# Transformer block: two gated feed-forwards around fox, differential and memory attention

A Trainium2 kernel in Tile, and a series of changes to it. Each change is traced through the code, then its result is given.

A `Stream` loads weight tiles by DMA into three raw buffers and splits each half into a high and a low F32R part for the matmuls on TensorE. The block runs a gated feed-forward, a mix of fox, differential and memory attention with merge gates, and a second gated feed-forward, each adding its normed result to `x_sb`. Projections accumulate in four `mm` PSUM banks, while transposes, attention scores and outputs share two `tr` and two `s` banks. `Fillers` interleaves small attention and normalisation steps between projection pieces, running at most one step per call. Under `tc.manual_schedule()` instructions keep the order in which the code issues them on each engine, and semaphores generated from tile accesses order the engines among themselves, with PSUM tracked by bank.

## The inputs

The reference program's inputs, by name, type and shape:

~~~text
x: float32 [1, 256, 2048]
mem: float32 [1, 256, 2048]
ffn1_pre_g: float32 [1, 2048]
ffn1_w_gate: float32 [1, 2048, 5632]
ffn1_w_up: float32 [1, 2048, 5632]
ffn1_w_down: float32 [1, 5632, 2048]
ffn1_post_g: float32 [1, 2048]
mix_pre_g: float32 [1, 2048]
w_in: float32 [1, 2048, 5128]
fox_f_bias: float32 [1, 8]
diff_lambda_q1: float32 [1, 64]
diff_lambda_k1: float32 [1, 64]
diff_lambda_q2: float32 [1, 64]
diff_lambda_k2: float32 [1, 64]
diff_head_g: float32 [1, 128]
mem_norm_g: float32 [1, 2048]
w_mem_kv: float32 [1, 2048, 1024]
w_branch_fox: float32 [1, 1024, 2048]
w_branch_diff: float32 [1, 512, 2048]
w_branch_mem: float32 [1, 512, 2048]
w_merge_gate: float32 [1, 2048, 6144]
b_merge_gate: float32 [1, 6144]
w_out: float32 [1, 2048, 2048]
mix_post_g: float32 [1, 2048]
ffn2_pre_g: float32 [1, 2048]
ffn2_w_gate: float32 [1, 2048, 5632]
ffn2_w_up: float32 [1, 2048, 5632]
ffn2_w_down: float32 [1, 5632, 2048]
ffn2_post_g: float32 [1, 2048]
~~~

## The kernel

This version passes the check below.

~~~python
import math
from contextlib import ExitStack
import concourse.bass as bass
import concourse.tile as tile
from concourse import mybir
from concourse._compat import with_exitstack
F32 = mybir.dt.float32
F32R = mybir.dt.float32r
BF16 = mybir.dt.bfloat16
AF = mybir.ActivationFunctionType
ALU = mybir.AluOpType
AX = mybir.AxisListType
PSUM = bass.MemoryType.PSUM
P = 128
D = 2048
S = 256
KT = D // P
FF = 5632
FT = FF // P
NB = 428
EPS = 1e-6
LAM_INIT = 0.8 - 0.6 * math.exp(-0.3 * 0)
NEG = -1e30
C_G1, C_GM, C_GMEM, C_G2, C_B, C_HG = 0, 16, 32, 48, 64, 112
N_COLS = 113
class Stream:
    def __init__(self, nc, raw_pool, split_pool, n_raw, n_split):
        self.nc = nc
        self.raw_pool, self.split_pool = raw_pool, split_pool
        self.raw_bufs, self.split_bufs = n_raw, n_split
        self.aps, self.plan, self.left = [], [], []
        self.raw, self.split = {}, {}
        self.loaded = self.done = self.pos = self.used = 0
        self.extra_pool = None
    def add(self, name, *aps, extra=()):
        n = len(self.aps)
        self.aps += aps
        self.left += [2] * len(aps)
        for half in range(2):
            for i in range(len(aps)):
                self.plan.append((name, n + i, half, half in extra))
    def new_raw(self):
        t = self.raw_pool.tile([P, D], F32, tag="raw", name="raw")
        self.raw[self.loaded] = t
        self.loaded += 1
        return t, self.aps[self.loaded - 1]
    def load(self):
        first = next((i for i, n in enumerate(self.left) if n), len(self.aps))
        while self.loaded < min(first + self.raw_bufs, len(self.aps)):
            t, ap = self.new_raw()
            self.nc.sync.dma_start(out=t[:, :ap.shape[-1]], in_=ap)
    def ahead(self, most=8):
        for _ in range(most):
            if self.done == len(self.plan):
                break
            _, r, half, extra = self.plan[self.done]
            if extra:
                if self.extra_pool is None:
                    break
                pool, tag = self.extra_pool, "x"
            else:
                if sum(not p[3] for p in self.plan[self.used:self.done]) == self.split_bufs:
                    break
                pool, tag = self.split_pool, ""
            self.load()
            w = self.aps[r].shape[-1] // 2
            src = self.raw[r][:, half * w:(half + 1) * w]
            hi = pool.tile([P, D // 2], F32R, tag="hi" + tag, name="hi")
            lo = pool.tile([P, D // 2], F32R, tag="lo" + tag, name="lo")
            n = 2 if self.done == 0 else 1
            for i in range(n):
                o = slice(i * w // n, (i + 1) * w // n)
                self.nc.scalar.copy(out=hi[:, o], in_=src[:, o])
                self.nc.vector.tensor_tensor(out=lo[:, o], in0=src[:, o], in1=hi[:, o].bitcast(F32), op=ALU.subtract)
            self.split[self.done] = (hi, lo)
            self.left[r] -= 1
            if not self.left[r]:
                del self.raw[r]
            self.done += 1
        self.load()
    def take(self, name, n=1):
        j = self.pos
        assert all(p[0] == name for p in self.plan[j:j + n]), (self.plan[j], name)
        self.ahead()
        self.pos += n
        return [self.split.pop(i) for i in range(j, j + n)]
    def release(self, n=1):
        self.used += n
        assert self.used <= self.pos
@with_exitstack
def tile_block(ctx, tc, x, mem, f1gu, f1d, wqk, wv, wmkv, wgate, wbr, wout, f2gu, f2d,
               cols, rows, lamv, fbias, cf, cb, rope, out):
    nc = tc.nc
    pers = ctx.enter_context(tc.tile_pool(name="pers", bufs=1, side="left"))
    rawp = ctx.enter_context(tc.tile_pool(name="rawp", bufs=3, side="left"))
    splitp = ctx.enter_context(tc.tile_pool(name="splitp", bufs=4, side="left"))
    small = ctx.enter_context(tc.tile_pool(name="small", bufs=4, side="left"))
    mmp = ctx.enter_context(tc.tile_pool(name="mmp", bufs=4, space=PSUM))
    trp = ctx.enter_context(tc.tile_pool(name="trp", bufs=2, space=PSUM))
    sp = ctx.enter_context(tc.tile_pool(name="sp", bufs=2, space=PSUM))
    x_sb = pers.tile([P, 2, D], F32, name="x_sb")
    colt = pers.tile([P, N_COLS], F32, name="colt")
    ident = pers.tile([P, P], F32, name="ident")
    mhalf = pers.tile([P, 1], F32, name="mhalf")
    nc.vector.memset(mhalf, -0.5)
    nc.scalar.dma_start(out=ident, in_=cf[:, 0:P])
    nc.scalar.dma_start(out=colt, in_=cols)
    warm = small.tile([P, 1], F32, name="warm")
    nc.scalar.activation(out=warm, in_=mhalf, func=AF.Silu)
    st = Stream(nc, rawp, splitp, 3, 4)
    st.add("gu1", f1gu[0, 0], f1gu[1, 0])
    for m in range(1, FT):
        st.add("gate1", f1gu[0, m])
        st.add("up1", f1gu[1, m])
    for i in range(4 * 11):
        st.add("down1", f1d[i])
    for g in range(2):
        for n in range(2):
            for i in range(2):
                st.add("memkv", wmkv[4 * n + 2 * g + i])
    for i in range(24):
        st.add("v", wv[i])
    for i in range(20):
        st.add("qk", wqk[i])
    for m in range(KT):
        for b in range(3):
            st.add("gate", wgate[b * KT + m])
        st.add("br", wbr[m])
    for i in range(16):
        st.add("out", wout[i], extra={12: (1,), 13: (0, 1)}.get(i, ()))
    st.add("gu2", f2gu[0, 0], f2gu[1, 0])
    for m in range(1, FT):
        st.add("gate2", f2gu[0, m])
        st.add("up2", f2gu[1, m])
    for i in range(4 * 11):
        st.add("down2", f2d[i])
    class Fillers:
        def __init__(self, gap, most):
            self.gap, self.most, self.now, self.waiting, self.active = gap, most, 0, [], []
        def add(self, steps):
            self.waiting.append(list(steps))
        def __call__(self, drain=False):
            self.now += 1
            for u in self.active:
                if drain or self.now - u[0] >= self.gap:
                    u[1].pop(0)()
                    u[0] = self.now
                    if not u[1]:
                        self.active.remove(u)
                    return
            if self.waiting and len(self.active) < self.most:
                u = [self.now, self.waiting.pop(0)]
                u[1].pop(0)()
                if u[1]:
                    self.active.append(u)
        def left(self):
            return self.waiting or self.active
    fill = Fillers(3, 2)
    def mm_a(bank, w, kk, act, k, start, stop):
        hi, lo = w
        nc.tensor.matmul(bank, lhsT=hi[:, kk * P:(kk + 1) * P], rhs=act[:, k].rearrange("p s n -> p (s n)"),
                         start=start, stop=False)
        nc.tensor.matmul(bank[:, 0:S], lhsT=lo[:, kk * P:(kk + 1) * P], rhs=act[:, k, 0], start=False, stop=stop)
    def new_bank(name):
        return mmp.tile([P, 512], F32, tag="mm", name=name)
    def proj_a(name, act):
        bank = new_bank("mm_a")
        for half in range(2):
            w, = st.take(name)
            for kk in range(8):
                k = half * 8 + kk
                mm_a(bank, w, kk, act, k, k == 0, k == KT - 1)
            st.release()
            fill()
        return bank
    def proj_a2(name, act, inserts=()):
        banks = [new_bank("mm_a2") for _ in range(2)]
        inserts = dict(inserts)
        for half in range(2):
            ws = st.take(name, 2)
            for kk in range(8):
                k = half * 8 + kk
                inserts.get(k, lambda: None)()
                for i in range(2):
                    mm_a(banks[i], ws[i], kk, act, k, k == 0, k == KT - 1)
            st.release(2)
        return banks
    def mm_b(bank, piece, w, act, t, k0, start, stop):
        hi, lo = piece
        for kk in range(2):
            xh = act[:, k0 + kk, 0, t * P:(t + 1) * P]
            xl = act[:, k0 + kk, 1, t * P:(t + 1) * P]
            wh = hi[:, kk * w:(kk + 1) * w]
            wl = lo[:, kk * w:(kk + 1) * w]
            o = bank[:, 0:w]
            nc.tensor.matmul(o, lhsT=xh, rhs=wh, start=start and kk == 0, stop=False)
            nc.tensor.matmul(o, lhsT=xh, rhs=wl, start=False, stop=False)
            nc.tensor.matmul(o, lhsT=xl, rhs=wh, start=False, stop=stop and kk == 1)
    def proj_b(name, act, nk, w, banks=None, start=True, stop=True, lag=0, first_done=None, inserts=()):
        if banks is None:
            banks = [new_bank("mm_b") for _ in range(2)]
        pieces = nk // 2
        for i in range(pieces - lag):
            p, = st.take(name)
            for t in range(2):
                mm_b(banks[t], p, w, act, t, 2 * i, start and i == 0, stop and i == pieces - 1)
            st.release()
            fill()
        if lag:
            ws = st.take(name, lag)
            inserts = dict(inserts)
            for t in range(2):
                for j in range(lag):
                    i = pieces - lag + j
                    mm_b(banks[t], ws[j], w, act, t, 2 * i, start and i == 0, stop and i == pieces - 1)
                    if t == 1:
                        st.release()
                        inserts.get(j, lambda: None)()
                if t == 0:
                    first_done(banks[0])
        return banks
    def split_to(hi, lo, src, scale=None):
        if scale is None:
            nc.scalar.copy(out=hi, in_=src)
            nc.vector.tensor_tensor(out=lo, in0=src, in1=hi.bitcast(F32), op=ALU.subtract)
        else:
            nc.scalar.activation(out=hi, in_=src, func=AF.Copy, scale=scale)
            nc.vector.scalar_tensor_tensor(out=lo, in0=src, scalar=scale, in1=hi.bitcast(F32),
                                           op0=ALU.mult, op1=ALU.subtract)
    def rstd_of(acc, n, name, factor=1.0):
        f = factor ** -2
        ms = small.tile([P, 1], F32, tag="ms", name="ms_" + name)
        r = small.tile([P, 1], F32, tag="rstd", name="rstd_" + name, bufs=6)
        if acc.shape[-1] > 1:
            ssq = small.tile([P, 1], F32, tag="ssq", name="ssq_" + name)
            nc.vector.reduce_sum(out=ssq, in_=acc, axis=AX.X)
            acc = ssq
        nc.vector.tensor_scalar(out=ms, in0=acc, scalar1=f / n, scalar2=f * EPS, op0=ALU.mult, op1=ALU.add)
        nc.gpsimd.tensor_tensor(out=r, in0=ms, in1=mhalf, op=ALU.pow)
        return r
    def square_sum(acc, src):
        junk = small.tile([P, 512], BF16, tag="junk", name="junk", bufs=1)
        nc.scalar.activation(out=junk, in_=src, func=AF.Square, accum_out=acc)
    def chunk(src, t, c):
        return src[:, t, 512 * c:512 * (c + 1)]
    def token_rstd(src, t):
        acc = small.tile([P, 4], F32, tag="acc", name="acc")
        for c in range(4):
            square_sum(acc[:, c:c + 1], chunk(src, t, c))
        return rstd_of(acc, D, "tok")
    flip = [0]
    def transpose_to(dst, src, t, k0, gcol, pool):
        flip[0] ^= 1
        if flip[0]:
            tr = trp.tile([P, 4, P], F32, tag="tr", name="tr_h")
        else:
            tr = sp.tile([P, 4, P], F32, tag="s", name="tr_h2")
        tg = pool.tile([P, 4, P], F32, tag="tg", name="tg", bufs=2)
        for kk in range(4):
            nc.tensor.transpose(tr[:, kk], src[:, kk * P:(kk + 1) * P], ident)
        for kk in range(4):
            nc.scalar.activation(out=tg[:, kk], in_=tr[:, kk], func=AF.Copy, scale=colt[:, gcol + kk:gcol + kk + 1])
        hi = dst[:, k0:k0 + 4, 0, t * P:(t + 1) * P]
        lo = dst[:, k0:k0 + 4, 1, t * P:(t + 1) * P]
        nc.vector.tensor_copy(out=hi, in_=tg)
        nc.vector.tensor_tensor(out=lo, in0=tg, in1=hi.bitcast(F32), op=ALU.subtract)
    def chunk(src, t, c):
        return src[:, t, 512 * c:512 * (c + 1)]
    def token_rstd(src, t):
        acc = small.tile([P, 4], F32, tag="acc", name="acc")
        for c in range(4):
            square_sum(acc[:, c:c + 1], chunk(src, t, c))
        return rstd_of(acc, D, "tok")
    def row_of(rs, pool):
        tr = trp.tile([P, 512], F32, tag="tr", name="tr_row")
        for t in range(2):
            nc.tensor.matmul(tr[:, t * P:(t + 1) * P], lhsT=rs[t].to_broadcast([P, P]), rhs=ident,
                             start=True, stop=True)
        row = pool.tile([P, S], F32, name="rrow")
        nc.scalar.copy(out=row, in_=tr[:, 0:S])
        return row
    class PostProj:
        def __init__(self, name, act, nk, row, pool, factor):
            self.name, self.act, self.nk, self.row, self.pool, self.factor = name, act, nk, row, pool, factor
            self.fg = pool.tile([P, 2, D], F32, name="fg")
            self.acc = [small.tile([P, 4], F32, tag="acc", name="accp") for _ in range(2)]
            self.r = [None, None]
            self.g = {}
            self.load_g(0)
        def load_g(self, n):
            if n < 4:
                self.g[n] = self.pool.tile([P, 512], F32, tag="g", name="g_row", bufs=1)
                nc.scalar.dma_start(out=self.g[n], in_=rows[self.row:self.row + 1, 512 * n:512 * (n + 1)]
                                    .partition_broadcast(P)[:, 0])
        def gain(self, n, t, bank):
            nc.vector.tensor_tensor(out=chunk(self.fg, t, n), in0=bank, in1=self.g[n], op=ALU.mult)
        def evac(self, n, t, bank):
            self.gain(n, t, bank)
            square_sum(self.acc[t][:, n:n + 1], bank)
        def body(self):
            for n in range(3):
                banks = proj_b(self.name, self.act, self.nk, 512)
                for t in range(2):
                    self.evac(n, t, banks[t])
                self.load_g(n + 1)
        def last(self, **kw):
            return proj_b(self.name, self.act, self.nk, 512, **kw)
        def scale(self, t, bank):
            square_sum(self.acc[t][:, 3:4], bank)
            self.r[t] = rstd_of(self.acc[t], D, "post", self.factor)
            self.gain(3, t, bank)
        def update(self, t, c):
            xs = chunk(x_sb, t, c)
            nc.vector.scalar_tensor_tensor(out=xs, in0=chunk(self.fg, t, c), scalar=self.r[t], in1=xs,
                                           op0=ALU.mult, op1=ALU.add)
    def lr_sum(dst, bank, tmp_pool, scale=1.0):
        left = tmp_pool.tile([P, S], F32, tag="left", name="left", bufs=2)
        nc.scalar.activation(out=left, in_=bank[:, 0:S], func=AF.Copy, scale=scale)
        if scale == 1.0:
            nc.vector.tensor_tensor(out=dst, in0=bank[:, S:2 * S], in1=left, op=ALU.add)
        else:
            nc.vector.scalar_tensor_tensor(out=dst, in0=bank[:, S:2 * S], scalar=scale, in1=left,
                                           op0=ALU.mult, op1=ALU.add)
    def times_row(dst, row):
        if row is not None:
            nc.vector.tensor_tensor(out=dst, in0=dst, in1=row, op=ALU.mult)
    def ffn_up(idx, hT, stats, setup, inserts=()):
        first = []
        for m in range(FT):
            bu = None
            if m == 0:
                bg, bu = proj_a2(f"gu{idx}", hT, inserts)
                stats()
                first.append(proj_a(f"gate{idx}", hT))
                row, tp, gh = setup()
            else:
                bg = first.pop() if first else proj_a(f"gate{idx}", hT)
            ga = tp.tile([P, S], F32, tag="ga", name="ga", bufs=1)
            lr_sum(ga, bg, tp)
            times_row(ga, row)
            sg = tp.tile([P, S], F32, tag="sg", name="sg", bufs=1)
            nc.scalar.activation(out=sg, in_=ga, func=AF.Silu)
            times_row(sg, row)
            if bu is None:
                bu = proj_a(f"up{idx}", hT)
            up = tp.tile([P, S], F32, tag="ga", name="up", bufs=1)
            lr_sum(up, bu, tp)
            nc.vector.tensor_tensor(out=up, in0=sg, in1=up, op=ALU.mult)
            split_to(gh[:, m, 0], gh[:, m, 1], up)
        return gh
    ya_stack, yb_stack = ExitStack(), ExitStack()
    h1_stack, g1_stack = ExitStack(), ExitStack()
    hpool = h1_stack.enter_context(tc.tile_pool(name="hT1", bufs=1, side="left", reuse_waits="tile"))
    tp1 = h1_stack.enter_context(tc.tile_pool(name="ft1", bufs=1, side="left", reuse_waits="tile"))
    gp1 = g1_stack.enter_context(tc.tile_pool(name="gh1", bufs=1, side="right", reuse_waits="tile"))
    hT1 = hpool.tile([P, KT, 2, S], F32R, name="hT1")
    gh1 = gp1.tile([P, FT, 2, S], F32R, name="gh1")
    def load_x(c):
        for t in range(2):
            nc.sync.dma_start(out=chunk(x_sb, t, c), in_=x[t * P:(t + 1) * P, 512 * c:512 * (c + 1)])
    (rg, ag), (ru, au) = st.new_raw(), st.new_raw()
    load_x(0)
    nc.sync.dma_start(out=rg[:, 0:1024], in_=ag[:, 0:1024])
    nc.sync.dma_start(out=ru[:, 0:1024], in_=au[:, 0:1024])
    for c in range(1, 4):
        load_x(c)
    nc.sync.dma_start(out=rg[:, 1024:2048], in_=ag[:, 1024:2048])
    nc.sync.dma_start(out=ru[:, 1024:2048], in_=au[:, 1024:2048])
    def x_in(c):
        for t in range(2):
            transpose_to(hT1, chunk(x_sb, t, c), t, 4 * c, C_G1 + 4 * c, tp1)
    x_in(0)
    st.ahead(2)
    xr = []
    ffn_up(1, hT1, lambda: xr.extend(token_rstd(x_sb, t) for t in range(2)), lambda: (row_of(xr, hpool), tp1, gh1),
           {2: lambda: x_in(1), 6: lambda: x_in(2), 10: lambda: x_in(3)})
    h1_stack.close()
    yap = ya_stack.enter_context(tc.tile_pool(name="yap", bufs=1, side="left", reuse_waits="tile"))
    fg_stack = ExitStack()
    fgp = fg_stack.enter_context(tc.tile_pool(name="fg1", bufs=1, side="left", reuse_waits="tile"))
    mha = yap.tile([P, 8, 2, S], F32R, tag="y", name="mha")
    macc = [small.tile([P, 4], F32, name=f"macc{t}", bufs=1) for t in range(2)]
    order = [(c, t) for c in range(4) for t in range(2)]
    mem_c = {}
    def mem_load(i):
        if i < 8:
            c, t = order[i]
            mem_c[i] = fgp.tile([P, 512], F32, tag="mc", name="mem_c", bufs=2)
            nc.scalar.dma_start(out=mem_c[i], in_=mem[t * P:(t + 1) * P, 512 * c:512 * (c + 1)])
    def mem_turn(i, dst):
        c, t = order[i]
        m = mem_c.pop(i)
        transpose_to(dst, m, t, 4 * (c % 2), C_GMEM + 4 * c, fgp)
        square_sum(macc[t][:, c:c + 1], m)
        mem_load(i + 2)
    post1 = PostProj("down1", gh1, FT, 0, fgp, 0.5)
    mem_load(0)
    mem_load(1)
    for i in range(4):
        fill.add([lambda: None] * 2 + [lambda i=i: mem_turn(i, mha)])
    post1.body()
    banks = post1.last()
    for t in range(2):
        post1.scale(t, banks[t])
    g1_stack.close()
    mix = ExitStack()
    h2_stack = ExitStack()
    h2p = h2_stack.enter_context(tc.tile_pool(name="h2p", bufs=1, side="right", reuse_waits="tile"))
    ybp = yb_stack.enter_context(tc.tile_pool(name="ybp", bufs=1, side="right", reuse_waits="tile"))
    h2T = h2p.tile([P, KT, 2, S], F32R, tag="h", name="h2T")
    mhb = ybp.tile([P, 8, 2, S], F32R, tag="y", name="mhb")
    hr, mr = [], []
    def x1_update(i):
        if i < 8:
            post1.update(order[i][1], order[i][0])
    def x1_step(i):
        c, t = order[i]
        transpose_to(h2T, chunk(x_sb, t, c), t, 4 * c, C_GM + 4 * c, fgp)
        x1_update(i + 1)
    for i in range(4):
        fill.add([lambda i=i: (mem_turn(4 + i, mhb), x1_update(0) if i == 0 else None)])
        fill.add([lambda i=i: x1_step(i)])
    for i in range(4, 8):
        fill.add([lambda i=i: x1_step(i)])
    for t in range(2):
        fill.add([lambda t=t: hr.append(token_rstd(x_sb, t))])
    fill.add([lambda: mr.extend(rstd_of(macc[t], D, "mem") for t in range(2))])
    kv = []
    for n in range(2):
        kv.append(proj_b("memkv", mha, 8, 512, stop=False))
    for n in range(2):
        proj_b("memkv", mhb, 8, 512, banks=kv[n], start=False)
    while fill.left():
        fill(drain=True)
    fg_stack.close()
    zp = mix.enter_context(tc.tile_pool(name="zp", bufs=2, side="left", reuse_waits="tile"))
    at_stack = ExitStack()
    ap = at_stack.enter_context(tc.tile_pool(name="ap", bufs=1, side="right", reuse_waits="tile"))
    wk = at_stack.enter_context(tc.tile_pool(name="wk", bufs=2, side="right", reuse_waits="tile"))
    mem_k = ap.tile([P, 4, S], F32, name="mem_k")
    mem_v = ap.tile([P, 2, 512], F32, name="mem_v")
    mk = [wk.tile([P, 512], F32, tag="dqk", name="mk", bufs=4) for _ in range(2)]
    for t in range(2):
        nc.vector.tensor_scalar(out=mem_v[:, t], in0=kv[0][t], scalar1=mr[t], scalar2=None, op0=ALU.mult)
        nc.vector.tensor_scalar(out=mk[t], in0=kv[1][t], scalar1=mr[t], scalar2=None, op0=ALU.mult)
    def memk_transpose(hp):
        tr = trp.tile([P, 2, 2, P], F32, tag="tr", name="tr_mk")
        for hh in range(2):
            for t in range(2):
                o = (2 * hp + hh) * P
                nc.tensor.transpose(tr[:, hh, t], mk[t][:, o:o + P], ident)
        nc.scalar.copy(out=mem_k[:, 2 * hp:2 * hp + 2].rearrange("p h n -> p (h n)"),
                       in_=tr.rearrange("p h t n -> p (h t n)"))
    for hp in range(2):
        fill.add([lambda hp=hp: memk_transpose(hp)])
    vv = ap.tile([P, 2, 1536], F32, name="vv")
    zf = ap.tile([P, 2, 8], F32, name="zf")
    qkd = ap.tile([P, 8, S], F32, name="qkd")
    cbt = ap.tile([P, 3 * P + 16], BF16, name="cbt")
    nc.scalar.dma_start(out=cbt, in_=cb)
    identb = cbt[:, 0:P]
    m_fox = cbt[:, P:2 * P]
    m_diff = cbt[:, 2 * P:3 * P]
    sel = cbt[0:96, 3 * P:3 * P + 8]
    nsel = cbt[0:96, 3 * P + 8:3 * P + 16]
    ropet = ap.tile([P, 2, 2, 8], F32, name="ropet")
    nc.scalar.dma_start(out=ropet, in_=rope)
    lamw = wk.tile([P, 512], F32, tag="pt", name="lamw")
    lamt = lamw[:, 0:256].rearrange("p (a n) -> p a n", a=4)
    nc.scalar.dma_start(out=lamt, in_=lamv.partition_broadcast(P))
    fbt = ap.tile([P, 8], F32, name="fbt")
    nc.scalar.dma_start(out=fbt, in_=fbias.partition_broadcast(P)[:, 0])
    lam = ap.tile([P, 1], F32, name="lam")
    def lambda_of():
        lt = lamw[:, 256:384].rearrange("p (a n) -> p a n", a=2)
        ld = wk.tile([P, 2], F32, tag="ld", name="ld", bufs=1)
        le = wk.tile([P, 2], F32, tag="le", name="le", bufs=1)
        for i in range(2):
            nc.vector.tensor_tensor(out=lt[:, i], in0=lamt[:, 2 * i], in1=lamt[:, 2 * i + 1], op=ALU.mult)
        nc.vector.reduce_sum(out=ld, in_=lt, axis=AX.X)
        nc.scalar.activation(out=le, in_=ld, func=AF.Exp)
        nc.vector.tensor_tensor(out=lam, in0=le[:, 0:1], in1=le[:, 1:2], op=ALU.subtract)
        nc.vector.tensor_scalar(out=lam, in0=lam, scalar1=LAM_INIT, scalar2=None, op0=ALU.add)
    dqk = [wk.tile([P, 512], F32, tag="dqk", name="dqk", bufs=4) for _ in range(4)]
    segs = [(0, 512, lambda t, a, b: dqk[t][:, a:b]),
            (512, 1024, lambda t, a, b: dqk[2 + t][:, a:b]),
            (1024, 1536, lambda t, a, b: vv[:, t, 1024 + a:1024 + b]),
            (1536, 1544, lambda t, a, b: zf[:, t, a:b]),
            (1544, 2568, lambda t, a, b: vv[:, t, a:b])]
    def rope_apply(i):
        for t in range(2):
            v = dqk[2 * i + t].rearrange("p (g d) -> p g d", g=8)
            x1 = v[:, :, 0:8]
            x2 = v[:, :, 8:16]
            c = ropet[:, t, 0:1].to_broadcast([P, 8, 8])
            s = ropet[:, t, 1:2].to_broadcast([P, 8, 8])
            tw = wk.tile([P, 512], F32, tag="pt", name="rp")
            tm = [tw[:, 64 * j:64 * j + 64].rearrange("p (g d) -> p g d", g=8) for j in range(4)]
            for o, a, b in ((tm[0], x1, c), (tm[1], x2, s), (tm[2], x2, c), (tm[3], x1, s)):
                nc.vector.tensor_tensor(out=o, in0=a, in1=b, op=ALU.mult)
            nc.vector.tensor_tensor(out=x1, in0=tm[0], in1=tm[1], op=ALU.subtract)
            nc.vector.tensor_tensor(out=x2, in0=tm[2], in1=tm[3], op=ALU.add)
    def rope_transpose(i, hp):
        tr = trp.tile([P, 2, 2, P], F32, tag="tr", name="tr_d")
        for hh in range(2):
            for t in range(2):
                o = (2 * hp + hh) * P
                nc.tensor.transpose(tr[:, hh, t], dqk[2 * i + t][:, o:o + P], ident)
        dst = qkd[:, 4 * i + 2 * hp:4 * i + 2 * hp + 2].rearrange("p h n -> p (h n)")
        src = tr.rearrange("p h t n -> p (h t n)")
        if i == 0:
            nc.vector.tensor_scalar(out=dst, in0=src, scalar1=0.125, scalar2=None, op0=ALU.mult)
        else:
            nc.scalar.copy(out=dst, in_=src)
    f3 = ap.tile([96, S], BF16, name="f3")
    def forget_gate():
        d = {}
        def s1():
            utt = wk.tile([P, 512], F32, tag="pt", name="utt")
            nc.scalar.dma_start(out=utt, in_=cf[:, P:P + 2 * S])
            z = wk.tile([P, 2, 8], F32, tag="fz0", name="fz", bufs=1)
            a1 = wk.tile([P, 2, 8], F32, tag="fz1", name="fa", bufs=1)
            u = wk.tile([P, 2, 8], F32, tag="fz2", name="fu", bufs=1)
            w = wk.tile([P, 2, 8], F32, tag="fz3", name="fw", bufs=1)
            lw = wk.tile([P, 2, 8], F32, tag="fz4", name="flw", bufs=1)
            for t in range(2):
                nc.vector.tensor_tensor(out=z[:, t], in0=zf[:, t], in1=fbt, op=ALU.add)
            nc.vector.scalar_tensor_tensor(out=a1, in0=z, scalar=-1.0, in1=z, op0=ALU.mult, op1=ALU.max)
            nc.scalar.activation(out=u, in_=a1, func=AF.Exp, scale=-1.0)
            nc.vector.tensor_scalar(out=w, in0=u, scalar1=1.0, scalar2=None, op0=ALU.add)
            nc.scalar.activation(out=lw, in_=w, func=AF.Ln)
            nc.vector.scalar_tensor_tensor(out=u, in0=w, scalar=-1.0, in1=u, op0=ALU.add, op1=ALU.subtract)
            nc.vector.reciprocal(out=w, in_=w)
            nc.vector.tensor_tensor(out=u, in0=u, in1=w, op=ALU.mult)
            nc.vector.tensor_tensor(out=lw, in0=lw, in1=u, op=ALU.subtract)
            nc.vector.tensor_scalar(out=z, in0=z, scalar1=0.0, scalar2=None, op0=ALU.min)
            lf = wk.tile([P, 2, 96], F32, tag="lf", name="lf", bufs=1)
            nc.vector.memset(lf, 0.0)
            for r in range(3):
                nc.vector.tensor_tensor(out=lf[:, :, 32 * r:32 * r + 8], in0=z, in1=lw, op=ALU.subtract)
            d["ut"], d["lf"] = utt.rearrange("p (a n) -> p a n", a=2), lf
        def s2():
            ps = trp.tile([P, 512], F32, tag="tr", name="fps")
            for t in range(2):
                nc.tensor.matmul(ps[0:96, 0:S], lhsT=d["lf"][:, t], rhs=d["ut"][:, t], start=(t == 0), stop=(t == 1))
            ff = wk.tile([P, S], F32, tag="e", name="ff", bufs=6)[0:96]
            nc.vector.tensor_copy(out=ff, in_=ps[0:96, 0:S])
            pb = wk.tile([96, S], BF16, tag="fb", name="fb", bufs=1)
            for r in range(3):
                nc.vector.tensor_copy(out=pb, in_=ff)
                nc.vector.tensor_copy(out=f3[32 * r:32 * r + 32], in_=pb[32 * r:32 * r + 32])
                if r < 2:
                    nc.vector.tensor_tensor(out=ff, in0=ff, in1=pb, op=ALU.subtract)
        return [s1, s2]
    y_a = yap.tile([P, 8, 2, S], F32R, tag="y", name="y_a")
    y_b = ybp.tile([P, 8, 2, S], F32R, tag="y", name="y_b")
    def softmax_stats(s_ap, n, name, tag="e", bufs=6):
        nm = small.tile([P, 1], F32, tag="nm", name="nm_" + name)
        nc.vector.tensor_reduce(out=nm, in_=s_ap, axis=AX.X, op=ALU.max, negate=True)
        e = wk.tile([P, S], F32, tag=tag, name="e_" + name, bufs=bufs)
        sm = small.tile([P, 1], F32, tag="sm", name="sm_" + name)
        nc.scalar.activation(out=e[:, 0:n], in_=s_ap, func=AF.Exp, bias=nm, accum_out=sm)
        r = small.tile([P, 1], F32, tag="sr", name="sr_" + name)
        nc.vector.reciprocal(out=r, in_=sm)
        return e, r
    def softmax(s_ap, n, name):
        e, r = softmax_stats(s_ap, n, name)
        nc.vector.tensor_scalar(out=e[:, 0:n], in0=e[:, 0:n], scalar1=r, scalar2=None, op0=ALU.mult)
        return e
    def causal_pt(ps):
        tr = trp.tile([P, 3, P], F32, tag="tr", name="tr_p")
        nc.tensor.transpose(tr[:, 0], ps[0][:, 0:P], ident)
        nc.tensor.transpose(tr[:, 1], ps[1][:, 0:P], ident)
        nc.tensor.transpose(tr[:, 2], ps[1][:, P:S], ident)
        pt = wk.tile([P, 512], F32, tag="pt", name="pt")
        nc.vector.tensor_copy(out=pt[:, 0:3 * P], in_=tr.rearrange("p a n -> p (a n)"))
        return pt
    def fox_unit(h, q, k):
        d = {}
        def s1():
            s = sp.tile([P, 2, S], F32, tag="s", name="s_fox")
            d["e"] = []
            os = []
            for t in range(2):
                n = (t + 1) * P
                o = s[:, t, 0:n]
                os.append(o)
                nc.tensor.matmul(o, lhsT=q[:, t * P:(t + 1) * P], rhs=k[:, 0:n], start=True, stop=False)
                nc.tensor.matmul(o, lhsT=f3[:, t * P:(t + 1) * P], rhs=sel[:, h:h + 1].to_broadcast([96, n]),
                                 start=False, stop=False)
                nc.tensor.matmul(o, lhsT=nsel[:, h:h + 1].to_broadcast([96, P]), rhs=f3[:, 0:n],
                                 start=False, stop=False)
                nc.tensor.matmul(s[:, t, n - P:n], lhsT=identb, rhs=m_fox, start=False, stop=True)
            d["e"] = [softmax(os[t], (t + 1) * P, "f") for t in range(2)]
        def s2():
            d["pt"] = causal_pt(d["e"])
        def s3():
            o = trp.tile([P, 512], F32, tag="tr", name="o_fox")
            pt = d["pt"]
            nc.tensor.matmul(o[:, 0:S], lhsT=vv[:, 0, h * P:(h + 1) * P], rhs=pt[:, 0:S], start=True, stop=False)
            nc.tensor.matmul(o[:, P:S], lhsT=vv[:, 1, h * P:(h + 1) * P], rhs=pt[:, S:3 * P], start=False, stop=True)
            split_to(y_a[:, h, 0], y_a[:, h, 1], o[:, 0:S])
        return [s1, s2, s3]
    def diff_unit(h):
        d = {"p": []}
        def s1(m):
            s = sp.tile([P, 2, S], F32, tag="s", name="s_diff")
            for t in range(2):
                n = (t + 1) * P
                nc.tensor.matmul(s[:, t, 0:n], lhsT=qkd[64 * m:64 * m + 64, h, t * P:(t + 1) * P],
                                 rhs=qkd[64 * m:64 * m + 64, 4 + h, 0:n], start=True, stop=False)
                nc.tensor.matmul(s[:, t, n - P:n], lhsT=identb, rhs=m_diff, start=False, stop=True)
            for t in range(2):
                n = (t + 1) * P
                e, r = softmax_stats(s[:, t, 0:n], n, "d", "e1" if m else "e", 2 if m else 6)
                if m == 0:
                    nc.vector.tensor_scalar(out=e[:, 0:n], in0=e[:, 0:n], scalar1=r, scalar2=None, op0=ALU.mult)
                    d["p"].append(e)
                else:
                    p0 = d["p"][t][:, 0:n]
                    rl = small.tile([P, 1], F32, tag="rl", name="rl")
                    nc.vector.tensor_scalar(out=rl, in0=r, scalar1=lam, scalar2=-1.0, op0=ALU.mult, op1=ALU.mult)
                    nc.vector.scalar_tensor_tensor(out=p0, in0=e[:, 0:n], scalar=rl, in1=p0,
                                                   op0=ALU.mult, op1=ALU.add)
        def s2():
            d["pt"] = causal_pt(d["p"])
        def s3():
            o = trp.tile([P, 2, P], F32, tag="tr", name="o_diff")
            pt = d["pt"]
            v0 = vv[:, 0, 1024 + h * P:1024 + (h + 1) * P]
            v1 = vv[:, 1, 1024 + h * P:1024 + (h + 1) * P]
            nc.tensor.matmul(o[:, 0], lhsT=pt[:, 0:P], rhs=v0, start=True, stop=True)
            nc.tensor.matmul(o[:, 1], lhsT=pt[:, P:S], rhs=v0, start=True, stop=False)
            nc.tensor.matmul(o[:, 1], lhsT=pt[:, S:3 * P], rhs=v1, start=False, stop=True)
            yd = wk.tile([P, 2, P], F32, tag="yd", name="yd", bufs=2)
            for t in range(2):
                ssq = small.tile([P, 1], F32, tag="ssq", name="ssq")
                nc.scalar.activation(out=yd[:, t], in_=o[:, t], func=AF.Square, accum_out=ssq)
                r = rstd_of(ssq, P, "d")
                nc.vector.tensor_scalar(out=yd[:, t], in0=o[:, t], scalar1=r, scalar2=1.0 - LAM_INIT,
                                        op0=ALU.mult, op1=ALU.mult)
            d["yd"] = yd
        def s4():
            tr = trp.tile([P, 2, P], F32, tag="tr", name="tr_yd")
            for t in range(2):
                nc.tensor.transpose(tr[:, t], d["yd"][:, t], ident)
            split_to(y_b[:, h, 0], y_b[:, h, 1], tr.rearrange("p t n -> p (t n)"), scale=colt[:, C_HG:C_HG + 1])
        return [lambda: s1(0), lambda: s1(1), s2, s3, s4]
    def mem_unit(h, q):
        d = {}
        def s1():
            s = sp.tile([P, 2, S], F32, tag="s", name="s_mem")
            d["e"] = []
            for t in range(2):
                nc.tensor.matmul(s[:, t], lhsT=q[:, t * P:(t + 1) * P], rhs=mem_k[:, h], start=True, stop=True)
            d["e"] = [softmax(s[:, t], S, "m") for t in range(2)]
        def s2():
            tr = trp.tile([P, 2, 2, P], F32, tag="tr", name="tr_pm")
            for kb in range(2):
                for t in range(2):
                    nc.tensor.transpose(tr[:, kb, t], d["e"][t][:, kb * P:(kb + 1) * P], ident)
            pt = wk.tile([P, 512], F32, tag="pt", name="pt_m")
            nc.vector.tensor_copy(out=pt, in_=tr.rearrange("p a t n -> p (a t n)"))
            d["pt"] = pt
        def s3():
            o = trp.tile([P, 512], F32, tag="tr", name="o_mem")
            for kb in range(2):
                nc.tensor.matmul(o[:, 0:S], lhsT=mem_v[:, kb, h * P:(h + 1) * P], rhs=d["pt"][:, kb * S:(kb + 1) * S],
                                 start=(kb == 0), stop=(kb == 1))
            split_to(y_b[:, 4 + h, 0], y_b[:, 4 + h, 1], o[:, 0:S])
        return [s1, s2, s3]
    for n in range(6):
        banks = proj_b("v", h2T, KT, NB)
        if n == 0:
            hrow = row_of(hr, h2p)
        for a, b, dst in segs:
            lo_c, hi_c = max(a, n * NB), min(b, (n + 1) * NB)
            if lo_c < hi_c:
                for t in range(2):
                    o, i = dst(t, lo_c - a, hi_c - a), banks[t][:, lo_c - n * NB:hi_c - n * NB]
                    if t == 0:
                        nc.vector.tensor_scalar(out=o, in0=i, scalar1=hr[t], scalar2=None, op0=ALU.mult)
                    else:
                        nc.scalar.activation(out=o, in_=i, func=AF.Copy, scale=hr[t])
        if n == 0:
            fill.add([lambda_of])
        if n in (1, 2):
            fill.add([lambda i=n - 1: rope_apply(i), lambda i=n - 1: rope_transpose(i, 0),
                      lambda i=n - 1: rope_transpose(i, 1)])
        if n == 3:
            fill.most = 3
            fill.add(forget_gate())
            for h in range(4):
                fill.add(diff_unit(h))
    sc = 128.0 ** -0.5
    def head(name, scale=1.0):
        v = wk.tile([P, S], F32, tag="q", name=name, bufs=6)
        lr_sum(v, proj_a("qk", h2T), zp, scale=scale)
        times_row(v, hrow)
        return v
    for h in range(8):
        q = head("q", sc)
        fill.add(fox_unit(h, q, head("k")))
        if h % 2 == 1:
            fill.add(mem_unit(h // 2, head("mq", sc)))
    mg_stack = ExitStack()
    mT = None
    for m in range(KT):
        zs = []
        for b in range(3):
            z = zp.tile([P, S], F32, tag="z", name="z", bufs=4)
            lr_sum(z, proj_a("gate", h2T), zp)
            times_row(z, hrow)
            zs.append(z)
        if m == 0:
            while fill.left():
                fill(drain=True)
            at_stack.close()
            mgp = mg_stack.enter_context(tc.tile_pool(name="mgp", bufs=1, side="right", reuse_waits="tile"))
            mT = mgp.tile([P, KT, 2, S], F32R, name="mT")
        bb = [new_bank("mm_br") for _ in range(3)]
        lims = [(0, 8), (8, 12), (12, 16)]
        for half in range(2):
            w, = st.take("br")
            for kk in range(8):
                k = half * 8 + kk
                i = 0 if k < 8 else (1 if k < 12 else 2)
                mm_a(bb[i], w, kk, (y_a, y_b)[half], kk, k == lims[i][0], k == lims[i][1] - 1)
            st.release()
        acc = None
        for b in range(3):
            g = zs[b]
            c = C_B + b * KT + m
            nc.scalar.activation(out=g, in_=g, func=AF.Sigmoid, bias=colt[:, c:c + 1])
            br = zp.tile([P, S], F32, tag="br", name="br")
            lr_sum(br, bb[b], zp)
            nc.vector.tensor_tensor(out=g, in0=br, in1=g, op=ALU.mult)
            if acc is not None:
                nc.vector.tensor_tensor(out=g, in0=acc, in1=g, op=ALU.add)
            acc = g
        split_to(mT[:, m, 0], mT[:, m, 1], acc)
    mix.close()
    ya_stack.close()
    h3T = h2p.tile([P, KT, 2, S], F32R, tag="h", name="h3T")
    fg_stack = ExitStack()
    fgp = fg_stack.enter_context(tc.tile_pool(name="fgm", bufs=1, side="left", reuse_waits="tile"))
    st.extra_pool = fg_stack.enter_context(tc.tile_pool(name="xsplit", bufs=3, side="left", reuse_waits="tile"))
    post2 = PostProj("out", mT, KT, 1, fgp, 1.0)
    def x2_in(t, c):
        transpose_to(h3T, chunk(x_sb, t, c), t, 4 * c, C_G2 + 4 * c, fgp)
    h3r = []
    def first_half(bank):
        post2.scale(0, bank)
        for c in range(4):
            post2.update(0, c)
    post2.body()
    banks = post2.last(lag=7, first_done=first_half,
                       inserts={1: lambda: x2_in(0, 0), 2: lambda: x2_in(0, 1), 3: lambda: x2_in(0, 2),
                                4: lambda: (x2_in(0, 3), st.ahead(1))})
    post2.scale(1, banks[1])
    post2.update(1, 0)
    st.ahead(1)
    x2_in(1, 0)
    post2.update(1, 1)
    g2_stack, tp2_stack = ExitStack(), ExitStack()
    def setup2():
        row = row_of(h3r, h2p)
        fg_stack.close()
        mg_stack.close()
        yb_stack.close()
        tp = tp2_stack.enter_context(tc.tile_pool(name="ft2", bufs=1, side="right", reuse_waits="tile"))
        gp = g2_stack.enter_context(tc.tile_pool(name="gh2", bufs=1, side="left", reuse_waits="tile"))
        return row, tp, gp.tile([P, FT, 2, S], F32R, name="gh2")
    gh2 = ffn_up(2, h3T, lambda: h3r.extend(token_rstd(x_sb, t) for t in range(2)), setup2,
                 {2: lambda: (x2_in(1, 1), post2.update(1, 2)), 5: lambda: (x2_in(1, 2), post2.update(1, 3)),
                  7: lambda: x2_in(1, 3)})
    tp2_stack.close()
    h2_stack.close()
    with tc.tile_pool(name="fg2", bufs=1, side="right", reuse_waits="tile") as fgp:
        post3 = PostProj("down2", gh2, FT, 2, fgp, 0.5)
        def finish(t, bank):
            post3.scale(t, bank)
            for c in range(4):
                post3.update(t, c)
                nc.sync.dma_start(out=out[t * P:(t + 1) * P, 512 * c:512 * (c + 1)], in_=chunk(x_sb, t, c))
        post3.body()
        banks = post3.last(lag=4, first_done=lambda bank: finish(0, bank))
        finish(1, banks[1])
    g2_stack.close()
def _tiles_a(w):
    k, m = w.shape
    return w.reshape(k // P, P, m // P, P).transpose(2, 1, 0, 3).reshape(m // P, P, k)
def _tiles_b(w, n):
    k, m = w.shape
    return w.reshape(k // 512, 4, P, m // n, n).transpose(3, 0, 2, 1, 4).reshape(m // n * (k // 512), P, 4 * n)
def kernel(**inputs):
    import ml_dtypes
    import numpy as np
    import concourse.bacc as bacc
    from concourse.bass_utils import run_bass_kernel_spmd
    I = {n: np.asarray(a) for n, a in inputs.items()}
    W = {n: (a[0] if n not in ("x", "mem") else a) for n, a in I.items()}
    w_in = W["w_in"]
    fq, fk, fv, ff, dq, dk, dv, mq = np.split(w_in, np.cumsum([1024, 1024, 1024, 8, 512, 512, 512]), axis=1)
    qk = []
    for h in range(8):
        qk += [fq[:, P * h:P * (h + 1)], fk[:, P * h:P * (h + 1)]]
        if h % 2 == 1:
            qk.append(mq[:, P * (h // 2):P * (h // 2 + 1)])
    col = lambda v: v.reshape(-1, P).T
    cols = np.concatenate([col(W["ffn1_pre_g"]), col(W["mix_pre_g"]), col(W["mem_norm_g"]), col(W["ffn2_pre_g"]),
                           col(W["b_merge_gate"]), col(W["diff_head_g"])], axis=1)
    rows = np.stack([W["ffn1_post_g"], W["mix_post_g"], W["ffn2_post_g"]])
    lamv = np.stack([W["diff_lambda_q1"], W["diff_lambda_k1"], W["diff_lambda_q2"], W["diff_lambda_k2"]])
    i = np.arange(P)
    eye = np.eye(P, dtype=np.float32)
    tri = (i[:, None] <= i[None, :]).astype(np.float32)
    ut = np.zeros((P, 2, S), np.float32)
    ut[:, 0, :P] = tri
    ut[:, 0, P:] = 1.0
    ut[:, 1, P:] = tri
    cf = np.concatenate([eye, ut.reshape(P, 2 * S)], axis=1)
    m_fox = np.where(i[None, :] <= i[:, None], 0.0, NEG)
    m_diff = np.where(i[None, :] // 64 <= i[:, None] // 64, 0.0, NEG)
    sel = np.zeros((P, 8), np.float32)
    for h in range(8):
        sel[[h, 32 + h, 64 + h], h] = 1.0
    cb = np.concatenate([eye, m_fox, m_diff, sel, -sel], axis=1).astype(ml_dtypes.bfloat16)
    ang = (np.arange(S, dtype=np.float32)[:, None]
           * (np.float32(500000.0) ** (-np.arange(0, 16, 2, dtype=np.float32) / np.float32(16)))[None, :])
    rope = np.stack([np.cos(ang), np.sin(ang)], axis=1).astype(np.float32).reshape(2, P, 2, 8).transpose(1, 0, 2, 3)
    arrs = {
        "x": W["x"][0], "mem": W["mem"][0],
        "f1gu": np.stack([_tiles_a(W["ffn1_w_gate"]), _tiles_a(W["ffn1_w_up"])]),
        "f1d": _tiles_b(W["ffn1_w_down"], 512),
        "wqk": _tiles_a(np.concatenate(qk, axis=1)),
        "wv": _tiles_b(np.concatenate([dq, dk, dv, ff, fv], axis=1), NB),
        "wmkv": _tiles_b(np.concatenate([W["w_mem_kv"][:, 512:], W["w_mem_kv"][:, :512]], axis=1), 512),
        "wgate": _tiles_a(W["w_merge_gate"]),
        "wbr": _tiles_a(np.concatenate([W["w_branch_fox"], W["w_branch_diff"], W["w_branch_mem"]], axis=0)),
        "wout": _tiles_b(W["w_out"], 512),
        "f2gu": np.stack([_tiles_a(W["ffn2_w_gate"]), _tiles_a(W["ffn2_w_up"])]),
        "f2d": _tiles_b(W["ffn2_w_down"], 512),
        "cols": cols, "rows": rows, "lamv": lamv, "fbias": W["fox_f_bias"].reshape(1, 8),
        "cf": cf, "cb": cb, "rope": rope,
    }
    nc = bacc.Bacc("TRN2", target_bir_lowering=False, num_devices=1)
    arrays, args = {}, []
    for name, a in arrs.items():
        a = np.ascontiguousarray(a)
        arrays["in_" + name] = a
        args.append(nc.dram_tensor("in_" + name, a.shape, mybir.dt.from_np(a.dtype), kind="ExternalInput").ap())
    args.append(nc.dram_tensor("out_0", (S, D), F32, kind="ExternalOutput").ap())
    with tile.TileContext(nc) as tc:
        with tc.manual_schedule():
            tile_block(tc, *args)
    r = run_bass_kernel_spmd(nc, [arrays], core_ids=[0])
    return r.results[0]["out_0"].reshape(1, S, D)
~~~

## The check

Each version is built for the chip and then run in the instruction-level simulator with its race detector on. The run must end, and the outputs must be finite and agree with the reference within bounds. A version can fail by a data race (a PSUM bank conflict among them), a semaphore race, a deadlock, NaN or inf, wrong values, a read of memory that it has not written, or a refusal by the build. The simulator fills memory that was never written with NaN and refuses most reads of bytes that still belong to an earlier tile. Tile gives a tile its slot at its first write; tiles of one tag take their slots in the order in which the code first writes them, while other ready work may be reordered; a deadlock over slots is found when the kernel is built.

## Change 1, to the kernel above

~~~diff
--- before.py
+++ after.py
@@ -580,18 +580,16 @@
         def s1():
             s = sp.tile([P, 2, S], F32, tag="s", name="s_fox")
             d["e"] = []
-            os = []
             for t in range(2):
                 n = (t + 1) * P
                 o = s[:, t, 0:n]
-                os.append(o)
                 nc.tensor.matmul(o, lhsT=q[:, t * P:(t + 1) * P], rhs=k[:, 0:n], start=True, stop=False)
                 nc.tensor.matmul(o, lhsT=f3[:, t * P:(t + 1) * P], rhs=sel[:, h:h + 1].to_broadcast([96, n]),
                                  start=False, stop=False)
                 nc.tensor.matmul(o, lhsT=nsel[:, h:h + 1].to_broadcast([96, P]), rhs=f3[:, 0:n],
                                  start=False, stop=False)
                 nc.tensor.matmul(s[:, t, n - P:n], lhsT=identb, rhs=m_fox, start=False, stop=True)
-            d["e"] = [softmax(os[t], (t + 1) * P, "f") for t in range(2)]
+                d["e"].append(softmax(o, n, "f"))
         def s2():
             d["pt"] = causal_pt(d["e"])
         def s3():
@@ -603,25 +601,25 @@
         return [s1, s2, s3]
     def diff_unit(h):
         d = {"p": []}
-        def s1(m):
+        def s1(t):
+            n = (t + 1) * P
             s = sp.tile([P, 2, S], F32, tag="s", name="s_diff")
-            for t in range(2):
-                n = (t + 1) * P
-                nc.tensor.matmul(s[:, t, 0:n], lhsT=qkd[64 * m:64 * m + 64, h, t * P:(t + 1) * P],
+            er = []
+            for m in range(2):
+                o = s[:, m, 0:n]
+                nc.tensor.matmul(o, lhsT=qkd[64 * m:64 * m + 64, h, t * P:(t + 1) * P],
                                  rhs=qkd[64 * m:64 * m + 64, 4 + h, 0:n], start=True, stop=False)
-                nc.tensor.matmul(s[:, t, n - P:n], lhsT=identb, rhs=m_diff, start=False, stop=True)
-            for t in range(2):
-                n = (t + 1) * P
-                e, r = softmax_stats(s[:, t, 0:n], n, "d", "e1" if m else "e", 2 if m else 6)
-                if m == 0:
-                    nc.vector.tensor_scalar(out=e[:, 0:n], in0=e[:, 0:n], scalar1=r, scalar2=None, op0=ALU.mult)
-                    d["p"].append(e)
-                else:
-                    p0 = d["p"][t][:, 0:n]
-                    rl = small.tile([P, 1], F32, tag="rl", name="rl")
-                    nc.vector.tensor_scalar(out=rl, in0=r, scalar1=lam, scalar2=-1.0, op0=ALU.mult, op1=ALU.mult)
-                    nc.vector.scalar_tensor_tensor(out=p0, in0=e[:, 0:n], scalar=rl, in1=p0,
-                                                   op0=ALU.mult, op1=ALU.add)
+                nc.tensor.matmul(s[:, m, n - P:n], lhsT=identb, rhs=m_diff, start=False, stop=True)
+                er.append(softmax_stats(o, n, "d"))
+            (e0, r0), (e1, r1) = er
+            nc.vector.tensor_scalar(out=e1[:, 0:n], in0=e1[:, 0:n], scalar1=r1, scalar2=lam,
+                                    op0=ALU.mult, op1=ALU.mult)
+            nc.vector.scalar_tensor_tensor(out=e0[:, 0:n], in0=e0[:, 0:n], scalar=r0, in1=e1[:, 0:n],
+                                           op0=ALU.mult, op1=ALU.subtract)
+            d["p"].append(e0)
+        def s12():
+            s1(0)
+            s1(1)
         def s2():
             d["pt"] = causal_pt(d["p"])
         def s3():
~~~

The change makes each `diff_unit` score step handle one query block with both maps in one `s` tile, combines them with a new formula, takes every exponential tile from tag `e`, and runs fox softmaxes between score matmuls. Two things are to be checked: whether the six `e` slots suffice for all units in flight without a circular wait, and whether `e0` ends as the first softmax minus `lam` times the second.

`fill.most = 3` and a gap of 3 calls fix the order after `forget_gate`'s first step: first steps of diff units 0 and 1, `ff`, second steps of 0 and 1, first step of unit 2, then unit 0's `s2`. A score step writes two `e` tiles; `e1` dies at the closing `scalar_tensor_tensor`, `e0` in `causal_pt`. Live tiles peak at 2, 3, 3, 4, 5 and 6. Unit 3 starts after unit 2's `s2` and finishes both score steps before a fox unit is added; from there three active units hold two each. Six slots suffice, so no write waits on later code.

`tensor_scalar` leaves `e1` times `r1` times `lam`, and the next line writes `e0` times `r0` minus that. `r0` and `r1` are reciprocal row sums, so the difference is the intended one.

The maps use stationary rows 0 and 64 and one bank. `softmax_stats` reads that bank between them; bank-level dependencies hold map 1's matmul behind those reads, and the reads behind map 0's matmuls.

Verdict: it passes the check.

Result: the version passed the check.

## Change 2, on top of change 1

~~~diff
--- before.py
+++ after.py
@@ -543,7 +543,7 @@
             ps = trp.tile([P, 512], F32, tag="tr", name="fps")
             for t in range(2):
                 nc.tensor.matmul(ps[0:96, 0:S], lhsT=d["lf"][:, t], rhs=d["ut"][:, t], start=(t == 0), stop=(t == 1))
-            ff = wk.tile([P, S], F32, tag="e", name="ff", bufs=6)[0:96]
+            ff = wk.tile([P, S], F32, tag="e", name="ff", bufs=8)[0:96]
             nc.vector.tensor_copy(out=ff, in_=ps[0:96, 0:S])
             pb = wk.tile([96, S], BF16, tag="fb", name="fb", bufs=1)
             for r in range(3):
@@ -554,10 +554,10 @@
         return [s1, s2]
     y_a = yap.tile([P, 8, 2, S], F32R, tag="y", name="y_a")
     y_b = ybp.tile([P, 8, 2, S], F32R, tag="y", name="y_b")
-    def softmax_stats(s_ap, n, name, tag="e", bufs=6):
+    def softmax_stats(s_ap, n, name):
         nm = small.tile([P, 1], F32, tag="nm", name="nm_" + name)
         nc.vector.tensor_reduce(out=nm, in_=s_ap, axis=AX.X, op=ALU.max, negate=True)
-        e = wk.tile([P, S], F32, tag=tag, name="e_" + name, bufs=bufs)
+        e = wk.tile([P, S], F32, tag="e", name="e_" + name, bufs=8)
         sm = small.tile([P, 1], F32, tag="sm", name="sm_" + name)
         nc.scalar.activation(out=e[:, 0:n], in_=s_ap, func=AF.Exp, bias=nm, accum_out=sm)
         r = small.tile([P, 1], F32, tag="sr", name="sr_" + name)
@@ -580,16 +580,18 @@
         def s1():
             s = sp.tile([P, 2, S], F32, tag="s", name="s_fox")
             d["e"] = []
+            os = []
             for t in range(2):
                 n = (t + 1) * P
                 o = s[:, t, 0:n]
+                os.append(o)
                 nc.tensor.matmul(o, lhsT=q[:, t * P:(t + 1) * P], rhs=k[:, 0:n], start=True, stop=False)
                 nc.tensor.matmul(o, lhsT=f3[:, t * P:(t + 1) * P], rhs=sel[:, h:h + 1].to_broadcast([96, n]),
                                  start=False, stop=False)
                 nc.tensor.matmul(o, lhsT=nsel[:, h:h + 1].to_broadcast([96, P]), rhs=f3[:, 0:n],
                                  start=False, stop=False)
                 nc.tensor.matmul(s[:, t, n - P:n], lhsT=identb, rhs=m_fox, start=False, stop=True)
-                d["e"].append(softmax(o, n, "f"))
+            d["e"] = [softmax(os[t], (t + 1) * P, "f") for t in range(2)]
         def s2():
             d["pt"] = causal_pt(d["e"])
         def s3():
@@ -604,22 +606,18 @@
         def s1(t):
             n = (t + 1) * P
             s = sp.tile([P, 2, S], F32, tag="s", name="s_diff")
-            er = []
             for m in range(2):
                 o = s[:, m, 0:n]
                 nc.tensor.matmul(o, lhsT=qkd[64 * m:64 * m + 64, h, t * P:(t + 1) * P],
                                  rhs=qkd[64 * m:64 * m + 64, 4 + h, 0:n], start=True, stop=False)
                 nc.tensor.matmul(s[:, m, n - P:n], lhsT=identb, rhs=m_diff, start=False, stop=True)
-                er.append(softmax_stats(o, n, "d"))
+            er = [softmax_stats(s[:, m, 0:n], n, "d") for m in range(2)]
             (e0, r0), (e1, r1) = er
             nc.vector.tensor_scalar(out=e1[:, 0:n], in0=e1[:, 0:n], scalar1=r1, scalar2=lam,
                                     op0=ALU.mult, op1=ALU.mult)
             nc.vector.scalar_tensor_tensor(out=e0[:, 0:n], in0=e0[:, 0:n], scalar=r0, in1=e1[:, 0:n],
                                            op0=ALU.mult, op1=ALU.subtract)
             d["p"].append(e0)
-        def s12():
-            s1(0)
-            s1(1)
         def s2():
             d["pt"] = causal_pt(d["p"])
         def s3():
~~~

The change gives tag `e` eight slots, drops the tag arguments of `softmax_stats` and the unused `s12`, and issues both score groups of a fox or diff tile before their softmaxes. Two things are to be checked: whether the first group's scores in `s` survive the second group's `start=True` in that bank until `softmax_stats` reads them, and whether the enlarged `e` tag fits in `wk`'s share of SBUF.

`s` is `[P, 2, S]` in F32, 2 KiB, one bank. A `start=True` matmul clears written-bits and not data, and no matmul adds to the first group after its mask, so its bytes would stay. In `diff_unit`, however, the groups' operands `qkd[64 * m:64 * m + 64, ...]` start at partition 0 for `m = 0` and 64 for `m = 1`. These are two row tiles, which the page "PSUM — Partial Sum Buffer" of the Trainium skill forbids from writing one bank at the same time, leaving the ordering to software.

Eight `e` slots of 1 KiB take 8 KiB of `wk`, the same as the six `e` and two `e1` slots of the kernel above, so the size fits.

In `s1(0)` PE gets score 0 into `s[:, 0, 0:128]`, its mask, score 1 into `s[:, 1, 0:128]`, and its mask. The version it starts from read the bank between the maps; here both `softmax_stats` calls follow all four matmuls. No wait separates the two scores, and different row tiles of one tiling mode run concurrently, so to the race detector their writes to that bank race.

Verdict: it fails with a data race.

Result: the version failed with a data race.

~~~text
PsumBankConflict: PSUM bank conflict (core 0): PE WRITE(s_diff_7567) and the earlier PE WRITE(s_diff_7567) both use PSUM bank 6, partitions 0-31, and nothing orders them: the earlier instruction is PE instruction #4597 and engine PE is only synchronized with PE instructions through #4544. PSUM collision: two Tensor Engine matmuls from different row tiles (stationary operands at SBUF partitions 0 and 64, tiling mode 64x128) write the same PSUM bank quadrant (partitions 0-127 and 0-127) without ordering. The PE array runs different row tiles of one tiling mode concurrently; on trn2 this is NRT error 1004 (PSUM_COLLISION) at 4 or more fp32 columns per matmul and silently wrong sums at 1-2 columns. Order the two with a semaphore wait, or put them on different banks. (neuron-cc's scheduler fences such pairs, in a pass concourse does not run; Tile serializes the accesses to each PSUM bank.)
[cut]
~~~

## Change 3, on top of change 1

~~~diff
--- before.py
+++ after.py
@@ -292,10 +292,8 @@
                 self.g[n] = self.pool.tile([P, 512], F32, tag="g", name="g_row", bufs=1)
                 nc.scalar.dma_start(out=self.g[n], in_=rows[self.row:self.row + 1, 512 * n:512 * (n + 1)]
                                     .partition_broadcast(P)[:, 0])
-        def gain(self, n, t, bank):
+        def evac(self, n, t, bank):
             nc.vector.tensor_tensor(out=chunk(self.fg, t, n), in0=bank, in1=self.g[n], op=ALU.mult)
-        def evac(self, n, t, bank):
-            self.gain(n, t, bank)
             square_sum(self.acc[t][:, n:n + 1], bank)
         def body(self):
             for n in range(3):
@@ -306,9 +304,8 @@
         def last(self, **kw):
             return proj_b(self.name, self.act, self.nk, 512, **kw)
         def scale(self, t, bank):
-            square_sum(self.acc[t][:, 3:4], bank)
+            self.evac(3, t, bank)
             self.r[t] = rstd_of(self.acc[t], D, "post", self.factor)
-            self.gain(3, t, bank)
         def update(self, t, c):
             xs = chunk(x_sb, t, c)
             nc.vector.scalar_tensor_tensor(out=xs, in0=chunk(self.fg, t, c), scalar=self.r[t], in1=xs,
@@ -324,17 +321,14 @@
     def times_row(dst, row):
         if row is not None:
             nc.vector.tensor_tensor(out=dst, in0=dst, in1=row, op=ALU.mult)
-    def ffn_up(idx, hT, stats, setup, inserts=()):
-        first = []
+    def ffn_up(idx, hT, setup, inserts=()):
         for m in range(FT):
             bu = None
             if m == 0:
                 bg, bu = proj_a2(f"gu{idx}", hT, inserts)
-                stats()
-                first.append(proj_a(f"gate{idx}", hT))
                 row, tp, gh = setup()
             else:
-                bg = first.pop() if first else proj_a(f"gate{idx}", hT)
+                bg = proj_a(f"gate{idx}", hT)
             ga = tp.tile([P, S], F32, tag="ga", name="ga", bufs=1)
             lr_sum(ga, bg, tp)
             times_row(ga, row)
@@ -371,9 +365,9 @@
             transpose_to(hT1, chunk(x_sb, t, c), t, 4 * c, C_G1 + 4 * c, tp1)
     x_in(0)
     st.ahead(2)
-    xr = []
-    ffn_up(1, hT1, lambda: xr.extend(token_rstd(x_sb, t) for t in range(2)), lambda: (row_of(xr, hpool), tp1, gh1),
-           {2: lambda: x_in(1), 6: lambda: x_in(2), 10: lambda: x_in(3)})
+    def setup1():
+        return row_of([token_rstd(x_sb, t) for t in range(2)], hpool), tp1, gh1
+    ffn_up(1, hT1, setup1, {2: lambda: x_in(1), 6: lambda: x_in(2), 10: lambda: x_in(3)})
     h1_stack.close()
     yap = ya_stack.enter_context(tc.tile_pool(name="yap", bufs=1, side="left", reuse_waits="tile"))
     fg_stack = ExitStack()
@@ -410,18 +404,14 @@
     h2T = h2p.tile([P, KT, 2, S], F32R, tag="h", name="h2T")
     mhb = ybp.tile([P, 8, 2, S], F32R, tag="y", name="mhb")
     hr, mr = [], []
-    def x1_update(i):
-        if i < 8:
-            post1.update(order[i][1], order[i][0])
-    def x1_step(i):
-        c, t = order[i]
+    def x1_step(c, t):
+        post1.update(t, c)
         transpose_to(h2T, chunk(x_sb, t, c), t, 4 * c, C_GM + 4 * c, fgp)
-        x1_update(i + 1)
     for i in range(4):
-        fill.add([lambda i=i: (mem_turn(4 + i, mhb), x1_update(0) if i == 0 else None)])
-        fill.add([lambda i=i: x1_step(i)])
+        fill.add([lambda i=i: mem_turn(4 + i, mhb)])
+        fill.add([lambda i=i: x1_step(*order[i])])
     for i in range(4, 8):
-        fill.add([lambda i=i: x1_step(i)])
+        fill.add([lambda i=i: x1_step(*order[i])])
     for t in range(2):
         fill.add([lambda t=t: hr.append(token_rstd(x_sb, t))])
     fill.add([lambda: mr.extend(rstd_of(macc[t], D, "mem") for t in range(2))])
@@ -543,7 +533,7 @@
             ps = trp.tile([P, 512], F32, tag="tr", name="fps")
             for t in range(2):
                 nc.tensor.matmul(ps[0:96, 0:S], lhsT=d["lf"][:, t], rhs=d["ut"][:, t], start=(t == 0), stop=(t == 1))
-            ff = wk.tile([P, S], F32, tag="e", name="ff", bufs=6)[0:96]
+            ff = wk.tile([P, S], F32, tag="e", name="ff", bufs=8)[0:96]
             nc.vector.tensor_copy(out=ff, in_=ps[0:96, 0:S])
             pb = wk.tile([96, S], BF16, tag="fb", name="fb", bufs=1)
             for r in range(3):
@@ -554,10 +544,10 @@
         return [s1, s2]
     y_a = yap.tile([P, 8, 2, S], F32R, tag="y", name="y_a")
     y_b = ybp.tile([P, 8, 2, S], F32R, tag="y", name="y_b")
-    def softmax_stats(s_ap, n, name, tag="e", bufs=6):
+    def softmax_stats(s_ap, n, name):
         nm = small.tile([P, 1], F32, tag="nm", name="nm_" + name)
         nc.vector.tensor_reduce(out=nm, in_=s_ap, axis=AX.X, op=ALU.max, negate=True)
-        e = wk.tile([P, S], F32, tag=tag, name="e_" + name, bufs=bufs)
+        e = wk.tile([P, S], F32, tag="e", name="e_" + name, bufs=8)
         sm = small.tile([P, 1], F32, tag="sm", name="sm_" + name)
         nc.scalar.activation(out=e[:, 0:n], in_=s_ap, func=AF.Exp, bias=nm, accum_out=sm)
         r = small.tile([P, 1], F32, tag="sr", name="sr_" + name)
@@ -749,19 +739,27 @@
     h3r = []
     def first_half(bank):
         post2.scale(0, bank)
-        for c in range(4):
-            post2.update(0, c)
+        post2.update(0, 0)
+        post2.update(0, 1)
+    def ins(c):
+        if c + 2 < 4:
+            post2.update(0, c + 2)
+        x2_in(0, c)
     post2.body()
     banks = post2.last(lag=7, first_done=first_half,
-                       inserts={1: lambda: x2_in(0, 0), 2: lambda: x2_in(0, 1), 3: lambda: x2_in(0, 2),
-                                4: lambda: (x2_in(0, 3), st.ahead(1))})
+                       inserts={1: lambda: ins(0), 2: lambda: ins(1), 3: lambda: ins(2),
+                                4: lambda: (ins(3), st.ahead(1)), 5: lambda: (h3r.append(token_rstd(x_sb, 0)), st.ahead(1))})
     post2.scale(1, banks[1])
     post2.update(1, 0)
-    st.ahead(1)
     x2_in(1, 0)
     post2.update(1, 1)
+    x2_in(1, 1)
+    def insert_c(c):
+        post2.update(1, c)
+        x2_in(1, c)
     g2_stack, tp2_stack = ExitStack(), ExitStack()
     def setup2():
+        h3r.append(token_rstd(x_sb, 1))
         row = row_of(h3r, h2p)
         fg_stack.close()
         mg_stack.close()
@@ -769,9 +767,7 @@
         tp = tp2_stack.enter_context(tc.tile_pool(name="ft2", bufs=1, side="right", reuse_waits="tile"))
         gp = g2_stack.enter_context(tc.tile_pool(name="gh2", bufs=1, side="left", reuse_waits="tile"))
         return row, tp, gp.tile([P, FT, 2, S], F32R, name="gh2")
-    gh2 = ffn_up(2, h3T, lambda: h3r.extend(token_rstd(x_sb, t) for t in range(2)), setup2,
-                 {2: lambda: (x2_in(1, 1), post2.update(1, 2)), 5: lambda: (x2_in(1, 2), post2.update(1, 3)),
-                  7: lambda: x2_in(1, 3)})
+    gh2 = ffn_up(2, h3T, setup2, {8: lambda: insert_c(2), 12: lambda: insert_c(3)})
     tp2_stack.close()
     h2_stack.close()
     with tc.tile_pool(name="fg2", bufs=1, side="right", reuse_waits="tile") as fgp:
~~~

The change merges `gain` into `evac`, removes the early gate projection from `ffn_up`, reorders the residual updates, transposes and row statistics around both later norms, and gives tag `e` eight slots. Two things are to be checked: whether each `token_rstd` put in `h3r` follows all four `post2.update` calls of its row block, and whether every `h3T` chunk is written before `proj_a2` reads it.

For row block 0, `first_half` issues `post2.update(0, 0)` and `post2.update(0, 1)`; `ins(0)` and `ins(1)` issue columns 2 and 3 at pieces 1 and 2. `token_rstd(x_sb, 0)` stands at piece 5. For block 1, columns 0 and 1 are updated after `post2.scale(1, banks[1])`, columns 2 and 3 by `insert_c` inside `proj_a2`, and `setup2` computes `token_rstd(x_sb, 1)` only after `proj_a2` returns. Both statistics read finished rows, and `h3r` holds block 0 first.

`proj_a2` runs an insert before the matmuls of its `k`, and chunk `c` covers `k` from 4c to 4c + 3. Before the call, `x2_in` has written all four chunks of block 0 and chunks 0 and 1 of block 1, so `k` 0 to 7 are complete. `insert_c(2)` at 8 and `insert_c(3)` at 12 write the rest just before their readers.

`scale` calls `evac(3, t, bank)` before `rstd_of`, so all four `acc` columns are set. `ff` and `softmax_stats` both request eight `e` slots.

Verdict: it passes the check.

Result: the version passed the check.
